# A change to a kernel

A Trainium2 kernel in Tile. Each change is traced through the code before it is run; then its result is given, and at the end why.

## The reference

~~~python
import jax, jax.numpy as jnp
from jax import lax
import numpy as np
D_MODEL = 1024
BATCH = 1
SEQ = 4096
DEPTH = 1
N_META = 16
GRID_W = 64
HEAD_DIM = 64
N_Q_HEADS = 8
N_KV_HEADS = 2
GQA_GROUP = N_Q_HEADS // N_KV_HEADS
ATTN_WIDTH = N_Q_HEADS * HEAD_DIM
KV_WIDTH = N_KV_HEADS * HEAD_DIM
FOURIER_GROUPS = 8
FOURIER_GROUP_DIM = 64
FOURIER_WIDTH = FOURIER_GROUPS * FOURIER_GROUP_DIM
MIX_WIDTH = FOURIER_WIDTH + ATTN_WIDTH
IN_WIDTH = 2 * FOURIER_WIDTH + ATTN_WIDTH + 2 * KV_WIDTH + ATTN_WIDTH
SPLIT_POINTS = (FOURIER_WIDTH, 2 * FOURIER_WIDTH, 2 * FOURIER_WIDTH + ATTN_WIDTH,
                2 * FOURIER_WIDTH + ATTN_WIDTH + KV_WIDTH,
                2 * FOURIER_WIDTH + ATTN_WIDTH + 2 * KV_WIDTH)
Q_BLOCK = 128
ROPE_THETA = 10000.0
AXIS_ROT_DIM = HEAD_DIM // 2
AXIS_N_FREQ = AXIS_ROT_DIM // 2
EPS = 1e-6
kernel_name = "hymba_fnet_axial_gqa_encoder"
def rmsnorm(x, g):
    xf = x.astype(jnp.float32)
    y = xf * lax.rsqrt(jnp.mean(xf * xf, axis=-1, keepdims=True) + EPS)
    return (y * g.astype(jnp.float32)).astype(x.dtype)
def axial_rope_tables(n_tok):
    rows = n_tok // GRID_W
    j = jnp.arange(n_tok, dtype=jnp.int32)
    row = (j // GRID_W - rows // 2).astype(jnp.float32)
    col = (j % GRID_W - GRID_W // 2).astype(jnp.float32)
    freqs = 1.0 / (ROPE_THETA ** (jnp.arange(AXIS_N_FREQ, dtype=jnp.float32) * 2.0 / AXIS_ROT_DIM))
    ang = jnp.concatenate([row[:, None] * freqs, col[:, None] * freqs], axis=-1)
    ang = jnp.concatenate([jnp.zeros((N_META, HEAD_DIM // 2), jnp.float32), ang], axis=0)
    return jnp.cos(ang), jnp.sin(ang)
def apply_rope(x, cos, sin):
    b, h, l, d = x.shape
    xf = x.astype(jnp.float32).reshape(b, h, l, d // 2, 2)
    x0, x1 = xf[..., 0], xf[..., 1]
    out = jnp.stack([x0 * cos - x1 * sin, x0 * sin + x1 * cos], axis=-1)
    return out.reshape(b, h, l, d).astype(x.dtype)
def gqa_block(q_blk, k, v):
    s = jnp.einsum('bkgqd,bksd->bkgqs', q_blk, k).astype(jnp.float32) * (HEAD_DIM ** -0.5)
    p = jax.nn.softmax(s, axis=-1)
    return jnp.einsum('bkgqs,bksd->bkgqd', p.astype(v.dtype), v)
def fourier_branch(f_in, w_fmix, b_fmix):
    b, l, _ = f_in.shape
    f = f_in.reshape(b, l, FOURIER_GROUPS, FOURIER_GROUP_DIM).astype(jnp.float32)
    fr = jnp.real(jnp.fft.fftn(f, axes=(1, 3), norm='ortho')).astype(f_in.dtype)
    out = jnp.einsum('blgc,gcd->blgd', fr, w_fmix) + b_fmix
    return out.reshape(b, l, FOURIER_WIDTH)
def attention_branch(q, k, v, q_g, k_g, cos, sin, n_tok):
    b, l, _ = q.shape
    q = q.reshape(b, l, N_Q_HEADS, HEAD_DIM).transpose(0, 2, 1, 3)
    k = k.reshape(b, l, N_KV_HEADS, HEAD_DIM).transpose(0, 2, 1, 3)
    v = v.reshape(b, l, N_KV_HEADS, HEAD_DIM).transpose(0, 2, 1, 3)
    q = apply_rope(rmsnorm(q, q_g), cos, sin)
    k = apply_rope(rmsnorm(k, k_g), cos, sin)
    q = q.reshape(b, N_KV_HEADS, GQA_GROUP, l, HEAD_DIM)
    out_meta = gqa_block(q[:, :, :, :N_META], k, v)
    n_blk = n_tok // Q_BLOCK
    q_real = q[:, :, :, N_META:].reshape(b, N_KV_HEADS, GQA_GROUP, n_blk, Q_BLOCK, HEAD_DIM)
    q_real = q_real.transpose(3, 0, 1, 2, 4, 5)
    out_real = lax.map(lambda qb: gqa_block(qb, k, v), q_real)
    out_real = out_real.transpose(1, 2, 3, 0, 4, 5).reshape(b, N_KV_HEADS, GQA_GROUP, n_tok, HEAD_DIM)
    out = jnp.concatenate([out_meta, out_real], axis=3).reshape(b, N_Q_HEADS, l, HEAD_DIM)
    return out.transpose(0, 2, 1, 3).reshape(b, l, ATTN_WIDTH)
def setup_inputs(seed: int = 0) -> dict:
    key = jax.random.key(seed)
    ks = jax.random.split(key, 10)
    f32 = jnp.float32
    x = jax.random.normal(ks[0], (BATCH, SEQ, D_MODEL), f32)
    meta_tokens = jax.random.normal(ks[1], (N_META, D_MODEL), f32)
    norm_g = 1.0 + 0.05 * jax.random.normal(ks[2], (DEPTH, D_MODEL), f32)
    w_in = jax.random.normal(ks[3], (DEPTH, D_MODEL, IN_WIDTH), f32) * D_MODEL ** -0.5
    w_fmix = jax.random.normal(ks[4], (DEPTH, FOURIER_GROUPS, FOURIER_GROUP_DIM, FOURIER_GROUP_DIM), f32) * FOURIER_GROUP_DIM ** -0.5
    b_fmix = 0.02 * jax.random.normal(ks[5], (DEPTH, FOURIER_GROUPS, FOURIER_GROUP_DIM), f32)
    q_norm_g = 1.0 + 0.05 * jax.random.normal(ks[6], (DEPTH, HEAD_DIM), f32)
    k_norm_g = 1.0 + 0.05 * jax.random.normal(ks[7], (DEPTH, HEAD_DIM), f32)
    w_out = jax.random.normal(ks[8], (DEPTH, MIX_WIDTH, D_MODEL), f32) * MIX_WIDTH ** -0.5
    final_g = 1.0 + 0.05 * jax.random.normal(ks[9], (D_MODEL,), f32)
    return {"x": x, "meta_tokens": meta_tokens, "norm_g": norm_g, "w_in": w_in,
            "w_fmix": w_fmix, "b_fmix": b_fmix, "q_norm_g": q_norm_g, "k_norm_g": k_norm_g,
            "w_out": w_out, "final_g": final_g}
def reference(x, meta_tokens, norm_g, w_in, w_fmix, b_fmix, q_norm_g, k_norm_g, w_out, final_g):
    b, n_tok, d = x.shape
    cos, sin = axial_rope_tables(n_tok)
    meta = jnp.broadcast_to(meta_tokens.astype(x.dtype)[None], (b, N_META, d))
    h = jnp.concatenate([meta, x], axis=1)
    for i in range(DEPTH):
        u = rmsnorm(h, norm_g[i])
        proj = jnp.einsum('bld,de->ble', u, w_in[i])
        f_in, f_gate, q, k, v, a_gate = jnp.split(proj, SPLIT_POINTS, axis=-1)
        f_out = fourier_branch(f_in, w_fmix[i], b_fmix[i]) * jax.nn.silu(f_gate)
        a_out = attention_branch(q, k, v, q_norm_g[i], k_norm_g[i], cos, sin, n_tok) * jax.nn.silu(a_gate)
        mixed = jnp.concatenate([f_out, a_out], axis=-1)
        h = h + jnp.einsum('ble,ed->bld', mixed, w_out[i])
    h = rmsnorm(h, final_g)
    return h[:, N_META:]
_drawn_inputs = setup_inputs
def setup_inputs(seed=0):
    import zlib
    import numpy as np
    out = dict(_drawn_inputs(seed))
    spreads = {}
    factors = {'meta_tokens': 3.13, 'norm_g': 2.687, 'b_fmix': 6.819, 'q_norm_g': 8.0, 'k_norm_g': 8.0}
    for name, (base, spread) in spreads.items():
        noise = np.random.default_rng([zlib.crc32(name.encode()), seed]).standard_normal(out[name].shape)
        drawn = base * np.exp(spread * noise) if base else spread * noise
        out[name] = __import__('jax').numpy.asarray(drawn.astype(out[name].dtype))
    for name, factor in factors.items():
        out[name] = (out[name] * factor).astype(out[name].dtype)
    return out
~~~

## The kernel

This version passes the check below. Parts that the changes do not touch are left out, as marked.

~~~python
from contextlib import ExitStack
import numpy as np
import concourse.bass as bass
import concourse.tile as tile
from concourse import mybir
from concourse.masks import make_identity
F32 = mybir.dt.float32
F16 = mybir.dt.float16
BF16 = mybir.dt.bfloat16
I32 = mybir.dt.int32
AF = mybir.ActivationFunctionType
ALU = mybir.AluOpType
# ... lines 13 to 15 left out
P = 128
D = 1024
ND = 8
NTOK = 4096
NMETA = 16
L = NTOK + NMETA
NT = 32
HD = 64
NH = 8
NC_, NS_ = 264, 248
HALF = L // 2
# ... lines 27 to 32 left out
QB = 512
NQB = NTOK // QB
FNORM = float(1.0 / np.sqrt(np.float64(L) * HD))
def emit(tc, a):
    nc = tc.nc
    V, S, T, G = nc.vector, nc.scalar, nc.tensor, nc.gpsimd
    dma = nc.sync.dma_start
    top = ExitStack()
    with top:
        top.enter_context(tc.manual_schedule())
        def pool(st, name, bufs=1, space=None):
            kw = {} if space is None else {"space": space}
            return st.enter_context(tc.tile_pool(name=name, bufs=bufs, **kw))
# ... lines 46 to 48 left out
        v_d = dr.tile([NT + 1, P, 2, 129], F16, name="v_d")
        fg_d = dr.tile([NTOK, 512], F32, name="fg_d")
        ag_d = dr.tile([NTOK, 512], F32, name="ag_d")
        mf_d = dr.tile([NTOK, 512], F32, name="mf_d")
        r_d = dr.tile([2, HALF + 1], F32, name="r_d")
        acs_d = dr.tile([2, P, 9, 2, 512], F16, name="acs_d")
        ge_d = dr.tile([4, P, 512], F32, name="ge_d")
        wo_d = dr.tile([2, P, ND, D], F16, name="wo_d")
        cst = pool(top, "cst")
        id32 = cst.tile([P, P], F32, name="id32")
        make_identity(nc, id32)
        id16 = cst.tile([P, P], F16, name="id16")
        V.tensor_copy(id16, id32)
        def mm3(out, lh, ll, rh, rl, first, last, skip=False):
            T.matmul(out, lh, rh, start=first, stop=False, skip_group_check=skip)
            T.matmul(out, lh, rl, start=False, stop=False, skip_group_check=skip)
            T.matmul(out, ll, rh, start=False, stop=last, skip_group_check=skip)
        sh1, sh2 = pool(top, "sh1"), pool(top, "sh2", 2)
        acs = {}
        def acs_load(ty):
            t = sh1.tile([P, 9, 2, 512], F16, tag="w", name="acs")
            dma(t[:, 0:8], acs_d[ty, :, 0:8])
            dma(t[:, 8, 0], acs_d[ty, :, 8, 0])
            acs[ty] = t
        cts = []
        def ct_load(u):
            ct = sh2.tile([P, 2, 18, P], F16, tag="c", name="ct")
# ... lines 76 to 82 stand in the diff
        def k_load(runs):
            if not kk:
                kk.append(sh1.tile([P, 2, (NT + 1) * P], F16, tag="k", name="K0"))
                nc.gpsimd.memset(kk[0][:, :, L:], 0.0)
            for t0, t1 in runs:
                r = slice(t0 * P, min(t1 * P, L))
                nc.sync.dma_start_transpose(kk[0][:, :, r], k_d[r, 0:2 * P])
        qA, qB = [[], []], [[], []]
        def qload(b, ps=range(4)):
            for p in ps:
                nc.sync.dma_start_transpose(qA[b % 2][p], q_d[b * QB:(b + 1) * QB, 2 * P * p:2 * P * (p + 1)])
            for p in ps:
                dma(qB[b % 2][p][64:P], qA[b % 2][p][0:64])
        def q_start():
            for tag, qs, name in (("fh", qA[0], "qA0"), ("fl", qB[0], "qB0")):
                for p in range(4):
                    qs.append(sh2.tile([P, 2, QB], F16, tag=f"{tag}{p % 2}", name=f"{name}{p}"))
            for t in qB[0]:
                G.memset(t[0:64], 0.0)
            qload(0)
        ld = dict(cl=cl, cl_load=cl_load, qA=qA, qB=qB, qload=qload, q_start=q_start, kk=kk, k_load=k_load, sh1=sh1, sh2=sh2, acs=acs, acs_load=acs_load, cts=cts, ct_load=ct_load)
# ... lines 104 to 107 left out
def phase_a(tc, a, pool, mm3, id16, id32, sc):
    nc = tc.nc
    V, S, T, G = nc.vector, nc.scalar, nc.tensor, nc.gpsimd
    dma, adma = nc.sync.dma_start, nc.scalar.dma_start
    q_d, k_d, v_d, fg_d, ag_d, r_d, acs_d, ge_d, wo_d, ld = (
# ... lines 113 to 116 left out
    for i in range(0, 8, 2):
        n = fold[i * P:(i + 2) * P]
        rows = np.stack([n, (L - n) % L, HALF + n, HALF - n])
        need = [int(t) for t in np.unique((rows - NMETA) // P) if t >= 0]
        groups.append([t for t in sorted(need, key=lambda t: (min(t, 31 - t, abs(t - 15)), t)) if t not in order])
        order += groups[-1]
    assert sorted(order) == list(range(NT + 1))
    pos = {t: j for j, t in enumerate(order)}
    base, place = {}, {NT: NT}
# ... lines 126 to 128 left out
        place[tb] = 8 * (i // 4) + i % 4
        place[tr] = place[tb] + 4
    with ExitStack() as st:
# ... lines 132 to 140 left out
        wcs = ld["sh1"].tile([P, 2, ND, 512], F16, tag="w", name="wcs")
# ... lines 142 to 147 left out
        dch = wp.tile([P, P], F32, name="dch")
        ksb = [wp.tile([P, 2, 2, 2, HD], F16, name=f"ks{i}") for i in range(4)]
        vsb = [wp.tile([P, 2, 129], F16, name=f"vst{i}") for i in range(3)]
# ... lines 151 to 160 left out
        room = ld["sh1"].tile([P, 4, D], F32, tag="k", name="room")
# ... lines 162 to 166 left out
        def store(dst, src):
            if late[:1] == [None]:
                dma(dst, src)
            else:
                late.append((dst, src))
# ... lines 172 to 186 left out
        def stat_store(ts):
            c0, m = pos[ts[0]], len(ts)
            ps = pt.tile([P, 512], F32, tag="pt", name="pr")
# ... lines 190 to 203 left out
        def weff(c, hf):
            wt = wts[c]
            ps = pf.tile([P, 512], F32, tag="pf", name="pw")
# ... lines 207 to 236 left out
        def xload(t):
# ... lines 238 to 240 left out
            cs = w2.tile([P, 2, HD], F32, tag="cs", name="cs")
            dma(cs[:n], a["rope"][t, :n])
            xs[t] = [n, xt, cs]
        def xsplit(t):
            n, xt, cs = xs[t]
# ... lines 246 to 253 left out
        def proj(t, c0, c1):
            n, xh, xl, _ = xs[t]
            ps = pp.tile([P, 512], F32, tag="pp", name="ps")
# ... lines 257 to 266 left out
        def rot(t, src, lo, hi, w):
            n, m, tab, z = xs[t][0], hi - lo, xs[t][3], live[t]
            lo, hi = lo - z["o"], hi - z["o"]
            V.tensor_tensor(out=z["t1"][:n, lo:hi], in0=src,
                            in1=tab[:n, w, 0].unsqueeze(1).broadcast_to([n, m, HD]), op=ALU.mult)
            V.tensor_tensor(out=z["t2"][:n, lo:hi].rearrange("p h (i two)->p h i two", two=2),
                            in0=src.rearrange("p h (i two)->p h i two", two=2)[:, :, :, ::-1],
                            in1=tab[:n, w, 1].rearrange("p (i two)->p i two", two=2).unsqueeze(1)
                            .broadcast_to([n, m, HD // 2, 2]), op=ALU.mult)
        def tile_kv(t):
            n = xs[t][0]
            rt = rw[:n, pos[t]:pos[t] + 1]
# ... lines 279 to 285 left out
            S.activation(z["sq"][:n, 8 - o:10 - o], kp, AF.Square, scale=rt)
            vs = w2.tile([P, 2, HD], F32, tag="vs", name="vs")
            S.activation(vs[:n], kvp[:, P:].rearrange("p (h c)->p h c", c=HD), AF.Copy, scale=rt)
# ... lines 289 to 295 stand in the diff
            qp = proj(t, 256, 768).rearrange("p (h c)->p h c", c=HD)
            S.activation(live[t]["sq"][:n, 0:8], qp, AF.Square, scale=rw[:n, pos[t]:pos[t] + 1])
            rot(t, qp, 0, 8, 0)
        def tile_norm(t):
# ... lines 300 to 304 left out
            G.tensor_tensor(out=t1, in0=t1, in1=t2, op=ALU.add)
            V.tensor_reduce(ssq[:n, h0:], z["sq"][:n], axis=AX.X, op=ALU.add)
            V.tensor_scalar(out=ssq[:n, h0:], in0=ssq[:n, h0:], scalar1=1.0 / HD, scalar2=EPS,
                            op0=ALU.mult, op1=ALU.add)
            rsqrt(rq[:n, h0:], ssq[:n, h0:], f"rh{h0}{n}")
            V.tensor_scalar(out=rq[:n, h0:], in0=rq[:n, h0:], scalar1=rw[:n, pos[t]:pos[t] + 1], scalar2=None,
                            op0=ALU.mult)
            G.tensor_tensor(out=t1, in0=t1, in1=rq[:n, h0:].unsqueeze(2).broadcast_to([n, 10 - h0, HD]),
                            op=ALU.mult)
        def tile_gate(t, c0, dst):
            ps = proj(t, c0, c0 + 512)
# ... lines 316 to 319 left out
        def kst(t):
            return ksb[2 + pos[t] // 2 % 2] if t in base else ksb[(pos[t] + 1) // 2 % 2]
        def tile_stack(t):
# ... lines 323 to 328 left out
            if t in base:
                dk = live[t]["sq"][:, 8:10]
                G.tensor_tensor(out=dk, in0=kn, in1=keys[base[t]], op=ALU.subtract)
                kn = dk
            S.activation(ks[:n, :, 0], kn.unsqueeze(2).broadcast_to([n, 2, 2, HD]), AF.Copy)
            if t in base:
                V.tensor_tensor(out=ks[:n, :, 1], in0=kn.unsqueeze(2).broadcast_to([n, 2, 2, HD]), in1=ks[:n, :, 0],
                                op=ALU.subtract)
            else:
                V.tensor_tensor(out=ks[:n, :, 1, 1], in0=kn, in1=ks[:n, :, 0, 1], op=ALU.subtract)
# ... lines 339 to 344 stand in the diff
        fst = {}
        def first(i):
            return (i // 2 * 2 * P + i % 2 if i < 4 else 6 * P + 6 - first(7 - i)) if i < 8 else 4 * P
        def fold_load(i, k):
# ... lines 349 to 351 left out
            if k == 0 or i == 0:
                b = first(i)
                w = 2 * (n - 1) if i < 8 else n - 1
                for s, o in enumerate((b, L - b - w, HALF + b, HALF - b - w)):
                    if i == 8:
                        for e in range(2):
                            m = (n + 1 - e) // 2
                            dma(fst["rb", i][:, s, e:n:2], r_d[e:e + 1, o // 2:o // 2 + m].broadcast_to([P, m]))
                    elif i or s // 2 == k:
                        dma(fst["rb", i][:, s, :n], r_d[o % 2:o % 2 + 1, o // 2:o // 2 + n].broadcast_to([P, n]))
            sg = ld["sh2"].tile([P, 2, ND, P], F32, tag="c", name="sg")
            dma(sg[:, :, :, :n], a["fx"][i, k] if i < 8 else a["ft"][k])
            fst["sg", i, k] = sg
        def fold_scale(i, k, e):
# ... lines 366 to 370 left out
            G.tensor_tensor(out=sg[:, e, :, :n], in0=sg[:, e, :, :n],
                            in1=rr.unsqueeze(1).broadcast_to([P, ND, n]), op=ALU.mult)
        def fold_add(i, k):
# ... lines 374 to 376 left out
            V.tensor_tensor(out=p[:, :, :n], in0=sg[:, 0, :, :n], in1=sg[:, 1, :, :n], op=ALU.add)
            V.tensor_tensor(out=sg[:, 0, :, :n], in0=sg[:, 0, :, :n], in1=sg[:, 1, :, :n], op=ALU.subtract)
            fst["pd", i, k] = (p, sg[:, 0])
        def fold_hi(i, k, x):
            h = ld["sh2"].tile([P, ND, P], F16, tag=f"fh{x}", name=f"fh{x}")
            fst["h", i, k, x] = h
            S.activation(h, fst["pd", i, k][x], AF.Copy)
        def fold_lo(i, k, x):
# ... lines 385 to 394 stand in the diff
            ps = pf.tile([P, 512], F32, tag="pf", name="pf")
            o = ps[:m, :nn]
            for d in range(ND):
                mm3(o, h[:, d, :m], l[:, d, :m], w[0][:, d], w[1][:, d], d == 0, d == ND - 1)
            cs = slice(NC_, 512) if x else slice(0, NC_)
            if i == 8:
                for odd in range(2):
                    o = ps[32 * odd:32 * odd + NTAIL, :nn]
# ... lines 403 to 412 left out
                    dma(acs_d[odd, :, 8, 0, cs], tl)
            elif k == 0:
                f = w1.tile([P, NC_], F32, tag=f"f0{x}", name=f"f0{x}")[:, :nn]
                S.activation(f, o, AF.Copy, scale=1.0 / WS)
                fst["f", i, x] = f
# ... lines 418 to 434 stand in the diff
                    V.tensor_tensor(out=h, in0=ge, in1=g, op=ALU.add)
                    put(h, 0, 7 - i + 4 * x)
# ... lines 437 to 442 stand in the diff
                fold_scale(8, k, 1)
                fold_add(8, k)
# ... lines 445 to 448 left out
                pd.append(c)
            for x in range(2):
                f = w1.tile([P, ND, P], F32, tag="pq", name="pq")
                V.memset(f, 0.0)
                for c0, op in ((64, ALU.add), (32, ALU.subtract)):
# ... lines 454 to 456 left out
                V.tensor_tensor(out=f[:, :, 0:2], in0=f[:, :, 64:66], in1=mir, op=ALU.add)
# ... lines 458 to 463 left out
        def fix_load():
            fix["wst"] = w1.tile([P, ND, P], F32, tag="pq", name="wst").rearrange("p (e g) c -> p e g c", e=2)
            fix["sgn"] = wp.tile([P, 2], F32, name="sgn")
            dma(fix["wst"], a["wst"])
            dma(fix["sgn"], a["sgn"])
        def fix_prep():
            wst, sgn = fix["wst"], fix["sgn"]
            wv = w2.tile([P, ND, P], F32, tag="xt", name="wv").rearrange("p (e g) c -> p e g c", e=2)
            wvh, wvl = (ld["sh1"].tile([P, 2, 4, P], F16, tag=t, name=n) for t, n in (("mh", "wvh"), ("ml", "wvl")))
            V.scalar_tensor_tensor(out=wv[:, 0], in0=wst[:, 0], scalar=sgn[:, 0:1], in1=wst[:, 1],
                                   op0=ALU.mult, op1=ALU.add)
            V.scalar_tensor_tensor(out=wv[:, 1], in0=wst[:, 1], scalar=sgn[:, 0:1], in1=wst[:, 0],
                                   op0=ALU.mult, op1=ALU.add)
            S.activation(wvh, wv, AF.Copy, scale=WS)
            V.scalar_tensor_tensor(out=wvl, in0=wv, scalar=WS, in1=wvh, op0=ALU.mult, op1=ALU.subtract)
            ld["wv"] = (wvh, wvl)
        def wo_load(d):
            dma(room[:, d % 2], a["wo"][d * P:(d + 1) * P])
        def wo_split(d):
# ... lines 483 to 491 stand in the diff
        def start(i):
            return FOLD0 + PER2 * i // 2
# ... lines 494 to 525 left out
                at(o + 5, fold_lo, i, k, 1)
                at(o + 9, fproj, i, k, 0)
                at(o + 12, fproj, i, k, 1)
# ... lines 529 to 534 stand in the diff
        at(b + 2, tail)
        at(b + 6, fproj, 8, 0, 0)
        at(b + 9, fproj, 8, 0, 1)
        at(b + 6, ld["cl_load"])
        at(b + 6, ld["ct_load"], 1)
        at(b + 7, ld["ct_load"], 2)
        at(b + 12, ld["acs_load"], 1)
        at(b + 10, lambda: ld["q_start"]())
        at(b + 10, fix_load)
        at(b + 14, fix_prep)
        at(b + 4, ld["k_load"], [(NT, NT + 1), (0, 24)])
        ld["rest"] = [(24, NT)]
        def deal(slot):
            for f, args in plan.pop(slot, ()):
                f(*args)
        dma(g64, a["g"])
        V.tensor_scalar(out=g64, in0=g64, scalar1=WS, scalar2=None, op0=ALU.mult)
        for t in vsb:
            G.memset(t, 1.0)
        for t in ksb:
            G.memset(t, 0.0)
# ... lines 556 to 637 left out
        slot = 0
# ... lines 639 to 659 left out
def phase_b(tc, a, pool, mm3, id32, id16, sc):
    nc = tc.nc
    V, S, T, G = nc.vector, nc.scalar, nc.tensor, nc.gpsimd
    dma, dma_t = nc.sync.dma_start, nc.sync.dma_start_transpose
    q_d, k_d, v_d, fg_d, ag_d, mf_d, wo_d, ld = (
        sc[n] for n in ("q_d", "k_d", "v_d", "fg_d", "ag_d", "mf_d", "wo_d", "ld"))
    LAG = 5
    with ExitStack() as st:
        bp = pool(st, "bp")
        w1 = pool(st, "b1", 1)
        w2 = pool(st, "b2", 2)
        wk = pool(st, "bw", LAG + 3)
        sm = pool(st, "bs", 2)
        pm = pool(st, "pm", 4, PSUM)
        pq = pool(st, "pq", 2, PSUM)
        pv = pool(st, "pv", 1, PSUM)
        pp = pool(st, "po", 1, PSUM)
        rp = pool(st, "rl", 1)
        K = [ld["kk"][0], bp.tile([P, 2, (NT + 1) * P], F16, name="K1")]
        VV = bp.tile([P, NT + 1, 2, 129], F16, name="VV")
        qA, qB, qload = ld["qA"], ld["qB"], ld["qload"]
        for qs, name in ((qA[1], "qA1"), (qB[1], "qB1")):
            qs.extend(bp.tile([P, 2, QB], F16, name=f"{name}{p}") for p in range(4))
# ... lines 683 to 694 stand in the diff
                dma_t(K[1][:, :, r], k_d[r, 2 * P:4 * P])
        def v_load(i):
            if i == 0:
                dma(VV[:NMETA, NT], v_d[NT, :NMETA])
            s = slice(8 * i, 8 * i + 8)
            dma(VV[:, s], v_d[s].rearrange("t p a c->p t a c"))
# ... lines 701 to 706 left out
        wvh, wvl = ld["wv"]
        bs = w2.tile([P, 2, 512], F32, tag="xr", name="bs")
        bias, stk8 = bs[:, 0], bs[:, 1]
        stk = w1.tile([P, 2, 4, P], F32, tag="hh", name="stk")
        thl = w1.tile([P, 2, 2, 4, P], F16, tag="yo", name="thl")
        mos = w2.tile([P, 4, 512], F32, tag="ob", name="mo")
        fgs = {}
# ... lines 714 to 720 stand in the diff
        seq = [LAST] + ODD + EVEN + [LAST]
        sets = [(u, m) for u in range(1, 9) for m in range(2)] + [(9, 0)]
        es = w1.tile([P, 512], F32, tag="mt", name="es")
        def spread(t):
            v = t.rearrange("p g (e c)->p (g e) c", e=2)
            return v[:, :, 0:33], v[:, :, 33:]
        def banks(t):
            return t[:, 0:NC_].rearrange("p (a c)->p a c", a=8), t[:, NC_:].rearrange("p (a c)->p a c", a=8)
# ... lines 729 to 736 stand in the diff
                terms = [[(2 * c, c) for c in range(8)] + [(16, 8)]] if odd else \
                    [[(8 * ty + 2 * c, 4 * ty + c) for c in range(4)] + [(16 + ty, 8)] for ty in range(2)]
            elif odd:
                terms = [[(8 * part + 2 * k, c) for k, c in enumerate(((0, 2, 5, 7), (1, 3, 4, 6))[part])]
                         + [(16 + part, 8)]]
            else:
                terms = [[(4 * part + 2 * k, 4 * u[2] + 2 * k + part) for k in range(2)] + [(8 + part, 8)]]
            def one(x, slot, chunk, w, first, last):
# ... lines 745 to 756 stand in the diff
                mms += [z + (k == 0, k == len(row) - 1) for k, z in enumerate(row)]
            def gather():
                if u is LAST:
                    rows = slice(32 * odd, 32 * odd + 4)
                    for d, z in zip(spread(stk8[rows]), banks(ps[0][:4])):
                        S.activation(d, z, AF.Copy, scale=FNORM)
                elif part == 0:
                    S.activation(es, ps[0], AF.Copy, scale=FNORM)
                else:
                    for m in range(2):
                        for x, (d, z, e) in enumerate(zip(spread(stk[:, m]), banks(ps[0]), banks(es))):
                            V.scalar_tensor_tensor(out=d, in0=z, scalar=-FNORM if m and not x else FNORM, in1=e,
# ... lines 769 to 777 stand in the diff
        def trans(u, early):
            n, sk = (64, stk8) if seq[sets[u][0]] is LAST else (P, stk[:, sets[u][1]])
            if early:
                ps = pq.tile([P, 512], F32, tag="s", name="s").rearrange("p (g c)->p g c", c=P)
            else:
                ps = pp.tile([P, 512], F32, tag="po", name="s").rearrange("p (g c)->p g c", c=P)
            for g in range(4):
                T.transpose(ps[:, g, :n], sk[:n, g], id32[:n, :n])
            th, tl, thr, tlr = (thl[:, i, k, :, :n] for i in range(2) for k in range(2))
            S.activation(th, ps[:, :, :n], AF.Copy)
            S.activation(thr, th[:, :, ::-1], AF.Copy)
            def rest():
                V.tensor_tensor(out=tl, in0=ps[:, :, :n], in1=th, op=ALU.subtract)
                V.tensor_copy(tlr, tl[:, :, ::-1])
            if early:
                behind.append(rest)
            else:
                rest()
        def runs_of(i, ver):
            u, m = sets[i]
            if seq[u] is LAST:
# ... lines 799 to 801 left out
            k0, st, _ = seq[u]
# ... lines 803 to 807 left out
        def rows(d, t0, n, st):
            return d[t0:t0 + st * (n - 1) + 1:st]
        def fg_load(u):
            fgu = fgs[u] = w2.tile([P, 2, 512], F32, tag="fgb", name="fgu")
            if seq[sets[u][0]] is LAST:
                G.memset(fgu[0:64], 0.0)
            elif sets[u][1] == 0 and seq[sets[u][0]][0] < NMETA:
                G.memset(fgu[0:32, 0], 0.0)
            for ver in range(2):
                for p0, n, t0, st in runs_of(u, ver):
                    dma(fgu[p0:p0 + n, ver], rows(fg_d, t0, n, st))
        def mix(u, k, early):
            n, m = 64 if seq[sets[u][0]] is LAST else P, sets[u][1]
            mo = mos[:, 2 * (u % 2):2 * (u % 2) + 2]
            t = {}
            vers = (m, 1 - m) if k is None else (m ^ k,)
            for ver in vers:
                t[ver] = (pq if early else pp).tile([P, 512], F32, tag="s" if early else "po", name="t")
                for g in range(4):
                    mm3(t[ver][:n, g * P:(g + 1) * P], thl[:, ver ^ m, 0, g, :n], thl[:, ver ^ m, 1, g, :n],
                        wvh[:, ver, g], wvl[:, ver, g], True, True)
            for ver in vers:
                if early:
                    S.activation(mo[:n, ver], t[ver][:n], AF.Copy, scale=1.0 / WS)
                else:
# ... lines 833 to 851 stand in the diff
                if u is LAST:
                    parts = [50 if i < 5 else 52]
                else:
                    parts = [26 if i < 5 else 14] * 2
                for k, n in enumerate(parts):
                    flist.append(("begin", (i, k)))
# ... lines 858 to 864 stand in the diff
                    else:
                        flist.extend([("gap", GAPS[0]), ("t", (trans, z)), ("gap", GAPS[1]), ("t", (mix, z, 0)),
                                      ("gap", GAPS[2]), ("t", (mix, z, 1))])
                if i == 4:
                    flist.append(("gap", 2))
            for at, z in reversed(done):
# ... lines 871 to 879 stand in the diff
                    i, part = arg
                    mms, gather = dft_units(i, part, part == 0 and 0 < i < 5)
                    fcur.update(mms=mms, gather=gather, i=i, part=part)
                elif k == "d":
                    if n == 0:
                        return
                    n -= 1
                    fcur["mms"].pop(0)()
                elif k == "gap":
                    if early:
                        return
                    flist.pop(0)
                    if arg > 1:
                        flist.insert(0, ("gap", arg - 1))
                    return
                elif k == "gather":
                    i, part, end = arg
# ... lines 897 to 903 stand in the diff
                    if not early:
                        return
                    continue
                else:
                    if not heavy:
                        return
                    heavy -= 1
                    arg[0](*arg[1:], early)
                    if not early:
                        flist.pop(0)
                        return
                flist.pop(0)
        woh, wol = [], []
        def wo_load():
            woh.append(ld["sh1"].tile([P, ND, D], F16, tag="w", name="woh"))
            wol.extend(ld["sh2"].tile([P, 4, D], F16, tag="c", name="wol") for _ in range(2))
# ... lines 920 to 924 left out
        def max_units(i):
# ... lines 926 to 941 left out
            def meta():
                ps = range(4) if b else range(p, p + 2)
# ... lines 944 to 993 left out
        def step(h, kv, t, n, qa, qb, acc, banks, ob, gate, last):
            d = {}
            cs = slice(n * P, (n + 1) * P)
# ... lines 997 to 1015 left out
            def pvm():
                if t == 0:
                    acc.append(pv.tile([P, 512], F32, tag="o", name="o"))
# ... lines 1019 to 1021 left out
                for s in range(4):
                    cs = slice(s * P, (s + 1) * P)
# ... lines 1024 to 1050 left out
            mf = mfs[b, s] = ld["sh1"].tile([P, 512], F32, tag="ml", name="mf")
            dma(mf, mf_d[b * QB + s * P:b * QB + s * P + P])
        def mf_parts(b, s):
            mf = mfs.pop((b, s))
            hl = ld["sh1"].tile([P, 2, 512], F16, tag="mh", name="hl")
# ... lines 1056 to 1070 left out
        def out_tr(b, s):
            src = obs[b][:, s]
            hl = ld["sh1"].tile([P, 2, 512], F16, tag="ml", name="ah")
# ... lines 1074 to 1076 left out
                at = w1.tile([P, 8, P], F16, tag="at", name="at")
# ... lines 1078 to 1080 left out
        def out_units(b, s):
            d = {}
            def one(k, j):
                if j == 0:
                    d["po"] = pp.tile([P, 512], F32, tag="po", name="po")
                cs = slice(k * 512, (k + 1) * 512)
# ... lines 1087 to 1095 left out
        def out_end(b, s, d):
# ... lines 1097 to 1108 left out
            def scale(k):
                if k == 0:
                    d["yo"] = w1.tile([P, D], F32, tag="yo", name="yo")
                cs = slice(k * 512, (k + 1) * 512)
                V.scalar_tensor_tensor(out=d["yo"][:, cs], in0=hh[:, cs], scalar=rf, in1=fgb[0][:, cs],
                                       op0=ALU.mult, op1=ALU.mult)
                if k:
                    t0 = b * QB + s * P
# ... lines 1117 to 1137 left out
        f_step(50, 0)
# ... lines 1139 to 1141 left out
        INIT = 11
        while gs:
            rest = gs.pop(0)()
            catch_up()
            for f in rest or ():
                f()
            f_step(INIT, 2, True)
# ... lines 1149 to 1154 stand in the diff
                    gload(0)
        catch_up()
        red()
        queue, ends, parts = [], {}, []
        def draw():
            while not queue and len(ends) + 1 < len(pairs):
# ... lines 1161 to 1163 left out
            return queue.pop(0) if queue else None
        for k in range(AHEAD):
            rest = draw()()
            catch_up()
# ... lines 1168 to 1177 stand in the diff
        def block0(g, mid):
            if g == 8:
# ... lines 1180 to 1186 stand in the diff
                fgb.append(w2.tile([P, D], F32, tag="fgb", name="fgb"))
                dma(fgb[0], a["fgb"])
                wo_load()
                release()
        hv, lv = ([t.rearrange("p h (a c)->p (h a) c", c=P) for t in qs[NQB % 2]] for qs in (qA, qB))
        pend = []
        def flush():
            end = pend.pop(0)()
# ... lines 1195 to 1197 left out
        for i, (b, p) in enumerate(pairs):
# ... lines 1199 to 1202 left out
            elif i == 4:
# ... lines 1204 to 1213 left out
            for j, (qk, half, ex, pvm) in enumerate(units):
# ... lines 1215 to 1243 left out
                last = {}
                if i + 1 < len(pairs):
                    meta_, red_, fin_, put_ = ends.get(i + 1, (None,) * 4)
                    last = {60: red_}
# ... lines 1248 to 1283 left out
        def tail_tr(s):
            src = obs[b][:, s]
# ... lines 1286 to 1292 left out
        def tail_mm(s, part):
            if part == 0:
                accs[s] = [pm.tile([P, 512], F32, tag="m", name="m") for _ in range(2)]
            for k in range(2):
                cs = slice(k * 512, (k + 1) * 512)
# ... lines 1298 to 1302 left out
        def tail_end(s):
# ... lines 1304 to 1307 left out
            for k in range(2):
                cs = slice(k * 512, (k + 1) * 512)
# ... lines 1310 to 1323 left out
            t0 = b * QB + s * P
# ... lines 1325 to 1353 left out
def shape_constants():
    f16 = np.float16
# ... lines 1356 to 1361 left out
    dch = np.zeros((P, P))
# ... lines 1363 to 1374 left out
    cd = np.zeros((9, P, 2, 18, P), f16)
    cl = np.zeros((P, 2, 2, 18, 4), f16)
# ... lines 1377 to 1379 left out
        for p0, part in ((0, mh), (32, mh), (64, ml)):
            dst[p0 + lo:p0 + hi] = part * keep[:, None]
    for x, fn in enumerate((np.cos, np.sin)):
        def table(ns, ks, key):
            return split(fn(2 * np.pi * (np.outer(ns, ks) % L) / L) * wgt[key][ns][:, None])
# ... lines 1385 to 1398 left out
        for ty in range(2):
# ... lines 1400 to 1402 left out
            for v in range(2):
                mh, ml = table(ns, 4 * (P * v + np.arange(P)) + (2 if ty else 4), key)
                for part in range(2):
                    for k in range(2):
                        c = 2 * k + part
                        cd[5 + 2 * v + ty, :, x, 4 * part + 2 * k] = mh[c * P:c * P + P]
                        cd[5 + 2 * v + ty, :, x, 4 * part + 2 * k + 1] = ml[c * P:c * P + P]
                    rows_of(cd[5 + 2 * v + ty, :, x, 8 + part], mh[4 * P:], ml[4 * P:], t.start, t.stop, end % 2 == part)
            to = slice(1 - ty, 4, 2)
            mh, ml = table(ns, np.array([1026, 1030] if ty else [1028, HALF]), key)
            for c in range(4):
                cl[:, 1, x, 8 * ty + 2 * c, to] = mh[c * P:c * P + P]
                cl[:, 1, x, 8 * ty + 2 * c + 1, to] = ml[c * P:c * P + P]
            rows_of(cl[:, 1, x, 16 + ty, to], mh[4 * P:], ml[4 * P:], t.start, t.stop, end >= 0)
    j = np.arange(NTOK)
    f = np.float32
    fr = (f(1.0) / (f(10000.0) ** (np.arange(16, dtype=f) * f(2.0) / f(32.0)))).astype(f)
    row = (j // 64 - 32).astype(f)
    col = (j % 64 - 32).astype(f)
    ang = np.concatenate([row[:, None] * fr, col[:, None] * fr], axis=1).astype(np.float64)
    rope = np.zeros((NT + 1, P, 2, HD), f)
    co = np.repeat(np.cos(ang), 2, axis=1).astype(f).reshape(NT, P, HD)
    si = np.sin(ang).astype(f).reshape(NT, P, 32)
    rope[:NT, :, 0] = co
    rope[:NT, :, 1, 0::2] = -si
    rope[:NT, :, 1, 1::2] = si
    rope[NT, :, 0] = 1.0
# ... lines 1430 to 1436 stand in the diff
    x = np.asarray(x)[0]
    meta = np.asarray(meta_tokens)
    w = np.asarray(w_in)[0]
    h = np.concatenate([meta, x, meta[:1]], axis=0)
    ht = ca(h.T).reshape(ND, P, L + 1)
# ... lines 1442 to 1444 left out
    main = fx[..., :NM].reshape(P, 2, 2, ND, 8, P).transpose(4, 1, 0, 2, 3, 5)
    tail = fx[..., NM:].reshape(P, 2, 2, ND, NTAIL).transpose(1, 0, 2, 3, 4)
# ... lines 1447 to 1450 left out
    wst = np.zeros((P, 2, 4, P), f)
    for g in range(8):
        pr, e = g // 2, g % 2
        cs = slice(e * HD, e * HD + HD)
        b = e * HD
        wst[b:b + 33, 0, pr, cs] = wf[g, :33]
# ... lines 1457 to 1482 left out
~~~

## The check

Each version is built for the chip and then run in the instruction-level simulator with its race detector on. The run must end, and the outputs must be finite and agree with the reference within bounds. A version can fail by a data race, a semaphore race, a deadlock, NaN or inf, wrong values, a read of memory that it has not written, or a refusal by the build. The simulator fills memory that was never written with NaN and refuses most reads of bytes that still belong to an earlier tile. Tile gives a tile its slot at its first write; tiles of one tag take their slots in the order in which the code first writes them, while other ready work may be reordered; a deadlock over slots is found when the kernel is built. The race detector takes semaphore waits and drains, with what follows from them, as order. Queue order serves between TensorE's matmuls and transposes, except in the row-tile case below; on another engine it does not order a compute instruction's write after an earlier compute instruction's read, whatever the distance. It also counts as data races, when nothing orders them, two engines on one PSUM bank and 32-partition quadrant, reads included; two matmuls from different row tiles of one tiling mode into one bank and quadrant; and two Pool instructions in which different Q7 cores both read or both write the same 16 partitions, the cores being counted from each operand's start partition. A wait on an engine's compute instruction covers its earlier compute instructions. Most reads of SBUF or PSUM bytes last written under another tensor's name are refused, padding included.

## Change 1, to the kernel above

~~~diff
--- before.py
+++ after.py
@@ -76,7 +76,7 @@
             n = 18 if u < 5 else 10
             dma(ct[:, :, 0:n], a["cd"][u, :, :, 0:n])
             cts.append(ct)
-        cl = sh1.tile([P, 2, 2, 18, 4], F16, tag="cl", name="cl")
+        cl = sh1.tile([P, 2, 36 * 4 + 124], F16, tag="cl", name="cl")
         def cl_load():
             dma(cl, a["cl"])
         kk = []
@@ -289,7 +289,6 @@
             vst = vsb[pos[t] % 3]
             S.activation(vst[:n, :, 0:64], vs[:n], AF.Copy)
             G.tensor_tensor(out=vst[:n, :, 65:129], in0=vs[:n], in1=vst[:n, :, 0:64], op=ALU.subtract)
-            store(v_d[place[t], :n], vst[:n])
             rot(t, kp, 8, 10, 1)
         def tile_q(t):
             n = xs[t][0]
@@ -339,6 +338,7 @@
         def tile_tr(t):
             n, ks = xs.pop(t)[0], kst(t)
             z = live.pop(t)
+            store(v_d[place[t], :n], vsb[pos[t] % 3][:n])
             store(k_d[place[t] * P:place[t] * P + n], ks[:n].rearrange("p a w b c->p (a w b c)"))
             if t < NT:
                 adma(q_d[t * P:(t + 1) * P], z["qs"].rearrange("p h a c->p (h a c)"))
@@ -385,10 +385,16 @@
             l = ld["sh2"].tile([P, ND, P], F16, tag=f"fl{x}", name=f"fl{x}")
             fst["l", i, k, x] = l
             (V if x else G).tensor_tensor(out=l, in0=fst["pd", i, k][x], in1=fst["h", i, k, x], op=ALU.subtract)
+        lag = []
+        def lag_out():
+            while lag:
+                dma(*lag.pop(0))
         def even_load(i):
+            lag_out()
             fst["ge", i] = w1.tile([P, 512], F32, tag="ge", name="ge")
             dma(fst["ge", i], ge_d[7 - i])
         def fproj(i, k, x):
+            lag_out()
             w, nn = (wsn, NS_) if x else (wc, NC_)
             h, l = fst.pop(("h", i, k, x)), fst.pop(("l", i, k, x))
             m = P if i < 8 else 32 + NTAIL
@@ -418,17 +424,18 @@
             else:
                 f = fst.pop(("f", i, x))
                 def put(g, ty, j):
+                    lag_out()
                     hl = w2.tile([P, 2, NC_], F16, tag="ahl", name="ahl")[:, :, :nn]
                     S.activation(hl[:, 0], g, AF.Copy)
                     G.tensor_tensor(out=hl[:, 1], in0=g, in1=hl[:, 0], op=ALU.subtract)
-                    dma(acs_d[ty, :, j, :, cs], hl)
+                    lag.append((acs_d[ty, :, j, :, cs], hl))
                 g = w1.tile([P, NC_], F32, tag="fe1", name="fe1")[:, :nn]
                 V.scalar_tensor_tensor(out=g, in0=o, scalar=-1.0 / WS, in1=f, op0=ALU.mult, op1=ALU.add)
                 put(g, 1, i)
                 g = w1.tile([P, NC_], F32, tag="fe0", name="fe0")[:, :nn]
                 V.scalar_tensor_tensor(out=g, in0=o, scalar=1.0 / WS, in1=f, op0=ALU.mult, op1=ALU.add)
                 if i < 4:
-                    dma(ge_d[i, :, cs], g)
+                    lag.append((ge_d[i, :, cs], g))
                 else:
                     ge = fst["ge", i][:, cs]
                     h = w1.tile([P, NC_], F32, tag="fe1", name="fe1")[:, :nn]
@@ -437,6 +444,7 @@
                     V.tensor_tensor(out=g, in0=ge, in1=g, op=ALU.subtract)
                     put(g, 0, 7 - i + 4 * (1 - x))
         def tail():
+            lag_out()
             pd = []
             for k in range(2):
                 fold_scale(8, k, 0)
@@ -483,9 +491,11 @@
             wt, hl = room[:, d % 2], room[:, 2 + d % 2].bitcast(F16).rearrange("p (w c) -> p w c", w=2)
             S.activation(hl[:, 0], wt, AF.Copy, scale=WS)
             V.scalar_tensor_tensor(out=hl[:, 1], in0=wt, scalar=WS, in1=hl[:, 0], op0=ALU.mult, op1=ALU.subtract)
+        def wo_store(d):
+            hl = room[:, 2 + d % 2].bitcast(F16).rearrange("p (w c) -> p w c", w=2)
             for w in range(2):
                 dma(wo_d[w, :, d], hl[:, w])
-        FOLD0, PER2, SLOTS, WO0 = 8, 23, 4, 72
+        FOLD0, PER2, SLOTS, WO0 = 8, 23, 4, 70
         plan = {}
         def at(slot, f, *args):
             plan.setdefault(slot, []).append((f, args))
@@ -529,6 +539,7 @@
         for d in range(10):
             if d > 1:
                 at(WO0 + 3 * d, wo_split, d - 2)
+                at(WO0 + 3 * d + 3, wo_store, d - 2)
             if d < 8:
                 at(WO0 + 3 * d, wo_load, d)
         b = start(8) + 1
@@ -683,12 +694,9 @@
         nm = [bp.tile([P, P], F16, name=f"nm{i}") for i in range(2)]
         G.memset(K[1][:, :, L:], 0.0)
         G.memset(VV[:, NT], 0.0)
-        for t in qB[1]:
-            G.memset(t[0:64], 0.0)
         for t in nm:
             G.memset(t, 0.0)
         diag = bp.tile([8, 8, P], F16, name="diag")
-        V.tensor_copy(diag, id32[0:8, 0:8].unsqueeze(2).broadcast_to([8, 8, P]))
         pairs = [(b, p) for b in range(NQB) for p in range(4)]
         def k1_load():
             for r in (slice(NT * P, L), slice(0, NTOK // 2), slice(NTOK // 2, NTOK)):
@@ -714,7 +722,7 @@
         stk8 = stk8.rearrange("p (g c)->p g c", c=P)
         def fix_load():
             dma(bias, a["bias"])
-            V.memset(stk8[0:64], 0.0)
+            G.memset(stk8[0:64], 0.0)
         ODD = [(2 * P * v + 1, 2, 2) for v in range(4)]
         EVEN = [(4 * P * v + (4, 2)[ty], 4, ty) for v in range(2) for ty in range(2)]
         LAST = (None, None, None)
@@ -729,8 +737,13 @@
         def dft_units(i, part, spare):
             u, odd = seq[i], int(i < 5)
             if part == 0:
-                fcur["ct"] = ld["cl"][:, 1 - odd] if u is LAST else ld["cts"].pop(0)
+                fcur["ct"] = None if u is LAST else ld["cts"].pop(0)
             ct, src = fcur["ct"], ld["acs"][odd]
+            def table(rows, x, slot):
+                if u is LAST:
+                    o = 4 * (18 * x + slot)
+                    return ld["cl"][rows, 1 - odd, o:o + P]
+                return ct[rows, x, slot]
             mms = []
             ps = []
             if u is LAST:
@@ -745,12 +758,12 @@
                 if not ps:
                     ps.append((pv if spare else pp).tile([P, 512], F32, tag="o" if spare else "po", name="pd"))
                 cs = slice(0, NC_) if x == 0 else slice(NC_, 512)
-                r = ps[0][0:4 if u is LAST else P, cs]
+                r = ps[0][:, cs]
                 if chunk == 8:
-                    T.matmul(r, ct[0:96, x, slot], src[0:96, 8, 0, cs], start=False, stop=last,
+                    T.matmul(r, table(slice(0, 96), x, slot), src[0:96, 8, 0, cs], start=False, stop=last,
                              skip_group_check=True)
                 else:
-                    T.matmul(r, ct[:, x, slot + (w == 2)], src[:, chunk, int(w == 1), cs],
+                    T.matmul(r, table(slice(0, P), x, slot + (w == 2)), src[:, chunk, int(w == 1), cs],
                              start=first, stop=False, skip_group_check=True)
             for x in range(2):
                 row = [(x, s, c, w) for t in terms for s, c in t for w in range(1 if c == 8 else 3)]
@@ -769,9 +782,9 @@
                                                    op0=ALU.mult, op1=ALU.subtract if m and x else ALU.add)
             return [(lambda z=z: one(*z)) for z in mms], gather
         behind, held = [], []
-        def release():
-            while held:
-                dma(*held.pop(0))
+        def release(age=0):
+            while held and held[0][0] + age <= fcur["tick"]:
+                dma(*held.pop(0)[1:])
         def catch_up():
             while behind:
                 behind.pop(0)()
@@ -833,19 +846,17 @@
                     V.scalar_tensor_tensor(out=mo[:n, ver], in0=t[ver][:n], scalar=1.0 / WS, in1=bias[:n],
                                            op0=ALU.mult, op1=ALU.add)
             fgu = fgs[u]
-            if early:
-                G.tensor_tensor(out=mo[:n], in0=mo[:n], in1=bias[:n].unsqueeze(1).broadcast_to([n, 2, 512]),
-                                op=ALU.add)
-                G.tensor_tensor(out=mo[:n], in0=mo[:n], in1=fgu[:n], op=ALU.mult)
-            else:
+            for ver in vers:
+                if early:
+                    G.tensor_tensor(out=mo[:n, ver], in0=mo[:n, ver], in1=bias[:n], op=ALU.add)
                 G.tensor_tensor(out=mo[:n, ver], in0=mo[:n, ver], in1=fgu[:n, ver], op=ALU.mult)
             for ver in vers:
                 for p0, w, t0, st in runs_of(u, ver):
-                    held.append((rows(mf_d, t0, w, st), mo[p0:p0 + w, ver]))
+                    held.append((fcur["tick"], rows(mf_d, t0, w, st), mo[p0:p0 + w, ver]))
             if k != 0 and u + 2 < len(sets):
                 fg_load(u + 2)
         flist = []
-        fcur = {}
+        fcur = {"tick": 0}
         def f_fill():
             done = []
             for i, u in enumerate(seq):
@@ -858,7 +869,7 @@
                     flist.extend([("d", None)] * n)
                     flist.append(("gather", (i, k, k + 1 == len(parts))))
                     if i > 4:
-                        flist.append(("gap", 3))
+                        flist.append(("gap", 2))
                 for z in [z for z, (v, _) in enumerate(sets) if v == i]:
                     if i < 4:
                         done.append((len(flist), z))
@@ -871,9 +882,11 @@
                 d0, d1 = ((30, 48) if z % 2 else (10, 26))
                 flist.insert(at + d1, ("t", (mix, z, None)))
                 flist.insert(at + d0, ("t", (trans, z)))
-        GAPS = (4, 3, 2)
+        GAPS = (3, 3, 2)
         f_fill()
         def f_step(n, heavy, early=False):
+            fcur["tick"] += 1
+            release(2 if early else 6)
             while flist:
                 k, arg = flist[0]
                 if k == "begin":
@@ -897,7 +910,6 @@
                     fcur["gather"]()
                     if end and i and i + 2 < len(seq) - 1:
                         ld["ct_load"](i + 2)
-                    release()
                     if i == 4 and end:
                         ld["acs_load"](0)
                     flist.pop(0)
@@ -1149,6 +1161,11 @@
             n += 1
             if n == 1:
                 ld["k_load"](ld["rest"])
+            elif n == 4:
+                V.tensor_copy(diag, id32[0:8, 0:8].unsqueeze(2).broadcast_to([8, 8, P]))
+            elif n == 9:
+                for t in qB[1]:
+                    G.memset(t[0:64], 0.0)
             elif n in (7, 10, 13, 16):
                 v_load((n - 7) // 3)
                 if n == 16:
@@ -1168,10 +1185,9 @@
             for f in rest:
                 f()
             if k:
-                f_step(5, 1, True)
                 fin()
                 put()
-                f_step(INIT - 5, 1, True)
+                f_step(INIT, 2, True)
             else:
                 f_step(INIT, 2, True)
         assert fcur["i"] > 4 or fcur["i"] == 4 and len(fcur["mms"]) <= 26 and fcur["part"]
@@ -1180,7 +1196,7 @@
                 k1_load()
             catch_up()
             if g < 4 * 66:
-                f_step(2, 1)
+                f_step(2 if g % 2 else 1, 1)
                 if not flist and not fgb: print('dft ends', g)
             if not flist and not fgb:
                 assert g < 4 * 66 - 6
@@ -1430,7 +1446,7 @@
     sgn = np.ones((P, 2), f)
     sgn[33:64, 0] = -1
     sgn[97:128, 0] = -1
-    return {"dch": dch.astype(f), "cd": cd, "cl": cl, "rope": rope, "sgn": sgn}
+    return {"dch": dch.astype(f), "cd": cd, "cl": np.concatenate([cl.reshape(P, 2, 144), np.zeros((P, 2, 124), f16)], axis=2), "rope": rope, "sgn": sgn}
 def layout(x, meta_tokens, norm_g, w_in, w_fmix, b_fmix, q_norm_g, k_norm_g, w_out, final_g):
     ca = np.ascontiguousarray
     f = np.float32
~~~

### Trace

**Step 1. Hunks in order.**
- `cl`: [P,2,2,18,4] to [P,2,268] F16, tag "cl".
- `tile_kv` to `tile_tr`: the `v_d` store moves and reads `vsb[pos[t] % 3]`.
- `lag`/`lag_out`: `acs_d` and `ge_d` stores (tags "ahl", "fe0") are issued later.
- `wo_store` is split from `wo_split`; `WO0` goes from 72 to 70 (`room`, tag "k").
- Phase B: the `qB[1]` memsets and the `diag` copy move into the start loop; the `stk8` memset moves to Pool.
- `table`: LAST matmuls take 128 stationary columns and write all of `ps[0]`.
- `held` entries carry a tick; `release(age)` runs in `f_step`.
- `mix` loops over `vers`; gaps shrink; the AHEAD and block 0 step sizes change.
- Host `cl` is padded with zeros.

**Step 2. `cl` width.** Host: `cl.reshape(P, 2, 144)` plus 124 zeros makes 268, all float16, and the tile has 144 + 124 = 268. Offset `4 * (18 * x + slot)` matches the flattened [x][slot][4] order. First slice is 0:128. Last is x=1, slot=17: o = 140, ending at 268, exactly the tile end. The even terms reach slot 15 with `w == 2`, and 17 for chunk 8. `cl_load` fills every byte, so no column is unwritten. The tile grows by 496 bytes per partition; the total cannot be formed here.

**Step 3. LAST output rows.** Columns 4 to 127 of the stationary operand are other slots' finite numbers, so `ps[0]` rows 4 onward hold junk. `gather` reads `banks(ps[0][:4])` only. The Trainium skill's PSUM page says that a first matmul clears the bits of the bank over the quadrants written. All x=0 matmuls precede x=1's start, so the second clear hits a finished sum. Counts: odd 2·(8·3+1) = 50; even 2·2·13 = 52; they equal `parts`. `fcur["ct"] = None` is never indexed, since `table` tests LAST first.

**Step 4. `v_d` store.** Could `vsb` be rewritten before `tile_tr(t)`? It is rewritten by `tile_kv` three positions later. `tile_tr` also reads `live[t]["qs"]` and the `ksb` entry, which rotate over few positions. The calling loop and the `live` allocation are left out, so the exact lag is unseen. Where `late` still holds stores, the entry now arrives later than before and flushes at the same point, so that deferral is no longer than it was.

**Step 5. `lag`.** Run i<4, k=1: `put(g,1,i)` flushes, writes `hl`, and appends one entry; then the `ge_d` store is appended. Next `fproj` begins with `lag_out()`, before "fe0" or "ahl" is allocated again. For i≥4 there are three `put`s, each flushing the previous entry before taking a slot of the two "ahl" buffers.

Does a read of `ge_d` overtake its store? `even_load` calls `lag_out()` before `dma(fst["ge", i], ge_d[7 - i])`.

Does the last `acs_d` store escape? With `start(8)` = 100, b = 101. `tail` is at 103, `fproj(8,0,·)` at 107 and 110, `acs_load(1)` at 113. Each of the first three flushes, and the i=8 branch stores directly. `fproj(7,1,1)` falls before slot 110 on the visible spacing.

**Step 6. `wo_store`.** Iteration d places `split(d-2)` at 70+3d and `store(d-2)` at 73+3d. At that later slot the store was appended first, so the order is store(d-2), split(d-1), load(d+1). Split(d) reuses the same half only one group later. The last store is at 100; `k_load`, which takes tag "k" from `room`, is at 105.

**Step 7. `held` against `mos`.** `mos` has two halves, chosen by `u % 2`. Is the store of set z issued before `mix(z+2)` overwrites it? Early: one seq unit is 56 entries with 52 matmuls, so at 11 per step the two mixes are at least 4 ticks apart; age 2 issues the store at T+2. Late: one set costs 3+1+3+1+2+1 = 11 ticks, and the same half returns after 22 ticks at least; age 6 is enough. At the switch, mix 4 lies in unit 4 part 0, and mix 6 comes after part 1 plus gaps of 3 and 3. At the end `release()` with age 0 empties the list, since every tick is at most the present one. Entries are `held.pop(0)[1:]`, two operands.

**Step 8. AHEAD.** `f_step(11, 2, True)` replaces two calls with heavy 1. Could trans and its mix share one call, before `rest` writes `tl`? They are 16 or 18 entries apart, above 11, and `catch_up()` lies between calls. `fin` and `put` now run earlier; their banks are in left-out lines.

**Step 9. The assertion `g < 4 * 66 - 6`.** Steps alternate 1 and 2. Fourteen matmuls take 9 or 10 steps, plus gap 2; two parts are 23 or 24, two sets are 22: at most 46 per unit. Units 5 to 8: about 184. Unit 4 after its matmuls: 24. Unit 9: 35 + 2 and about 8 to 11. The total is 253 to 256, last g at 255, below 258, provided the early phase consumed unit 4. A full remaining part would add about 18 and break it. The early need is 208 matmuls, or 19 steps of 11; the loop runs at least to n = 16 and AHEAD adds more, with its value left out. Narrow, and not shown to fail.

**Step 10. Moved initialisations.** `diag` is written at n = 4. Its reader is left out; `red()` stands after the loop. The `qB[1]` memset at n = 9 precedes block 1, and the `qload` DMA writes 64:P, disjoint. Pool operands all start at partition 0, so core counts agree. `stk8` is SBUF, legal for Pool; ScalarE's rows come later, and Tile supplies the wait. In `mix`, the per-`ver` Pool operations cover both halves early and one late; each half is multiplied once.

**Step 11. Weighing.** No visible line fails. The riskiest new access is the delayed store from `mos`; `release(2 if early else 6)` against a spacing of at least 4 and 22 ticks closes it. The remaining doubt is the step count of step 9 and the unseen lag of `vsb`. The forecast is a pass.

Verdict before the run: it passes the check (chance of passing: 73 in 100).

### Result

The version passed the check. It also gave the right result on a Trainium2 chip.

## Why change 1 passed

A near version produced NaN or inf:

~~~text
NonfiniteError: ge_d_67 has 31744 nan elements, 48.4375%
~~~

From that version to this one:

~~~diff
--- before.py
+++ after.py
@@ -386,11 +386,12 @@
             fst["l", i, k, x] = l
             (V if x else G).tensor_tensor(out=l, in0=fst["pd", i, k][x], in1=fst["h", i, k, x], op=ALU.subtract)
-        def even_load(i):
-            fst["ge", i] = w1.tile([P, 512], F32, tag="ge", name="ge")
-            dma(fst["ge", i], ge_d[7 - i])
         lag = []
         def lag_out():
             while lag:
                 dma(*lag.pop(0))
+        def even_load(i):
+            lag_out()
+            fst["ge", i] = w1.tile([P, 512], F32, tag="ge", name="ge")
+            dma(fst["ge", i], ge_d[7 - i])
         def fproj(i, k, x):
             lag_out()
~~~

The easiest break was the deferred `ge_d` store. `fproj(i, 1, x)` for `i < 4` now only does `lag.append((ge_d[i, :, cs], g))`, while `even_load(i)` reads `ge_d[7 - i]`. The ordering Tile adds follows the accesses as the code issues them, so a load issued while its store still sits in the Python list `lag` has no earlier write to wait for and reads unwritten DRAM. That rule comes from the code and the check's NaN fill.

The line that keeps it right is `lag_out()` at the head of `even_load`. The near version defines `even_load` without it. Its message fits: one load is P × 512 = 65536 elements, and 31744 = 128 × 248, which is `NS_`, or 48.4375%. So exactly the `x = 1` columns, 264 to 511, were missing. The `x = 0` half had been flushed by `lag_out()` in the following `fproj`. The load was likely `even_load(4)` on `ge_d[3]`, whose last store had just been queued by `fproj(3, 1, 1)`; the message does not name the index. With the flush, the store is issued first and the load waits for it.

The trace in hindsight. The forecast was right. Step 5 decided it: it asked whether the `ge_d` read could overtake its store and closed that with the `lag_out()` in `even_load`, the very line the near version lacks. Recounted: slots 100, 101, 103, 107, 110 and 113; 496 added bytes; 50 and 52 matmuls; 11 ticks per late set; 208 early matmuls in 19 steps. Steps 4, 8, 9 and 10 rested partly on left-out lines: the `vsb` lag, the banks of `fin` and `put`, `AHEAD`, and the `diag` reader. The pass settles these doubts for this build, the narrow `assert g < 4 * 66 - 6` included.

To carry over. When stores are queued in a Python list and issued later, check that every load of the same DRAM tile, not only the reuse of the source buffer, is preceded in code order by a flush of that list.
